# A change to a kernel

A Trainium2 kernel in Tile for eight cores. Each change is traced through the code before it is run; then its result is given, and at the end why.

## The inputs

From the reference program:

~~~python
D_MODEL = 1024
BATCH = 1
SEQ = 256
DEPTH = 1
SSM_WIDTH = D_MODEL // 2
SSM_GROUP = 16
SSM_GROUPS = SSM_WIDTH // SSM_GROUP
SSM_STATE = 64
DT_MIN = 1e-3
DT_MAX = 1e-1
ATTN_HEADS = 8
HEAD_DIM = 64
ATTN_WIDTH = ATTN_HEADS * HEAD_DIM
MOBA_BLOCK = 256
MOBA_TOPK = 3
Q_CHUNK = 16
D_FF = 4 * D_MODEL
RMS_EPS = 1e-6
NEG_INF = -1e30
IN_COLS = SSM_WIDTH + 3 * ATTN_WIDTH + 2 * D_MODEL
kernel_name = "hybrid_s5_moba_gated_block"
_drawn_inputs = setup_float32
def setup_float32(seed: int = 0) -> dict:
    key = jax.random.key(0)
    ks = jax.random.split(key, 24)
    f32 = jnp.float32
    def nrm(k, shape, scale):
        return jax.random.normal(k, shape, f32) * scale
    def gain(k):
        return 1.0 + 0.01 * jax.random.normal(k, (DEPTH, D_MODEL), f32)
    x = jax.random.normal(ks[0], (BATCH, SEQ, D_MODEL), f32)
    lam_re = -0.5 + 0.01 * jax.random.normal(ks[1], (DEPTH, SSM_GROUPS, SSM_STATE), f32)
    lam_im = (math.pi * jnp.arange(SSM_STATE, dtype=f32))[None, None, :] \
        + 0.01 * jax.random.normal(ks[2], (DEPTH, SSM_GROUPS, SSM_STATE), f32)
    log_dt = jax.random.uniform(ks[3], (DEPTH, SSM_GROUPS), f32,
                                minval=math.log(DT_MIN), maxval=math.log(DT_MAX))
    return {
        "x": x,
        "g_pre_mix": gain(ks[4]),
        "w_in": nrm(ks[5], (DEPTH, D_MODEL, IN_COLS), D_MODEL ** -0.5),
        "lam_re": lam_re,
        "lam_im": lam_im,
        "log_dt": log_dt,
        "b_re": nrm(ks[6], (DEPTH, SSM_GROUPS, SSM_STATE, SSM_GROUP), (2 * SSM_GROUP) ** -0.5),
        "b_im": nrm(ks[7], (DEPTH, SSM_GROUPS, SSM_STATE, SSM_GROUP), (2 * SSM_GROUP) ** -0.5),
        "c_re": nrm(ks[8], (DEPTH, SSM_GROUPS, SSM_GROUP, SSM_STATE), (2 * SSM_STATE) ** -0.5),
        "c_im": nrm(ks[9], (DEPTH, SSM_GROUPS, SSM_GROUP, SSM_STATE), (2 * SSM_STATE) ** -0.5),
        "d_skip": nrm(ks[10], (DEPTH, SSM_WIDTH), 1.0),
        "w_glu": nrm(ks[11], (DEPTH, SSM_WIDTH, SSM_WIDTH), SSM_WIDTH ** -0.5),
        "b_glu": nrm(ks[12], (DEPTH, SSM_WIDTH), 0.01),
        "w_branch_a": nrm(ks[13], (DEPTH, SSM_WIDTH, D_MODEL), SSM_WIDTH ** -0.5),
        "w_branch_b": nrm(ks[14], (DEPTH, ATTN_WIDTH, D_MODEL), ATTN_WIDTH ** -0.5),
        "w_out": nrm(ks[15], (DEPTH, D_MODEL, D_MODEL), D_MODEL ** -0.5),
        "g_post_mix": gain(ks[16]),
        "g_pre_ffn": gain(ks[17]),
        "w_ff1": nrm(ks[18], (DEPTH, D_MODEL, D_FF), D_MODEL ** -0.5),
        "w_ff2": nrm(ks[19], (DEPTH, D_FF, D_MODEL), D_FF ** -0.5),
        "g_post_ffn": gain(ks[20]),
    }
def setup_float32(seed=0):
    import zlib
    import numpy as np
    out = dict(_drawn_inputs(seed))
    spreads = {}
    factors = {'g_pre_mix': 5.971,
     'lam_re': 200.0,
     'b_glu': 62.422,
     'g_post_mix': 200.0,
     'g_pre_ffn': 200.0,
     'g_post_ffn': 200.0,
     'lam_im': 35.56,
     'log_dt': 40.056,
     'b_re': 50.28,
     'b_im': 50.416,
     'c_re': 50.008,
     'c_im': 49.168}
    for name, (base, spread) in spreads.items():
        noise = np.random.default_rng([zlib.crc32(name.encode()), seed]).standard_normal(out[name].shape)
        drawn = base * np.exp(spread * noise) if base else spread * noise
        out[name] = __import__('jax').numpy.asarray(drawn.astype(out[name].dtype))
    for name, factor in factors.items():
        out[name] = (out[name] * factor).astype(out[name].dtype)
    return out
def setup_inputs():
    return {k: jnp.asarray(v).astype(jnp.bfloat16) for k, v in setup_float32(0).items()}
~~~

## The kernel

This version passes the check below.

~~~python
import math
import concourse.bass as bass
from concourse import mybir
ALL = ("core_a", "core_b", "hbm")
BF = mybir.dt.bfloat16
F32 = mybir.dt.float32
F32R = mybir.dt.float32r
F16 = mybir.dt.float16
I32 = mybir.dt.int32
OP = mybir.AluOpType
ACTF = mybir.ActivationFunctionType
GROUP = [list(range(8))]
NEG = -1e30
EPS = 1e-6
MAGIC = 12582912.0
TWO_PI = 6.2831849
def input_shard_spec():
    cols = (None, None, ALL)
    return {
        "lam_re": (None, ALL, None),
        "lam_im": (None, ALL, None),
        "log_dt": (None, ALL),
        "b_re": (None, ALL, None, None),
        "b_im": (None, ALL, None, None),
        "c_re": (None, ALL, None, None),
        "c_im": (None, ALL, None, None),
        "d_skip": (None, ALL),
        "w_branch_a": cols,
        "w_branch_b": cols,
        "w_out": (None, ALL, None),
        "g_post_mix": (None, None),
        "w_ff1": cols,
        "w_ff2": (None, ALL, None),
    }
def kernel(tc, ins, outs):
    nc = tc.nc
    V, A, G, T, SP = nc.vector, nc.scalar, nc.gpsimd, nc.tensor, nc.sync
    out = outs[0][0]
    with (
        tc.sbuf_pool(name="sb", bufs=1) as sb,
        tc.psum_pool(name="ps", bufs=7) as psp,
        tc.psum_pool(name="pw", bufs=1) as pwp,
        tc.manual_schedule(),
    ):
        def bank(shape, dtype=F32, name="bank"):
            return psp.tile(shape, dtype, name=name, tag="bank")
        def t(shape, dtype=F32, name="t"):
            return sb.tile(shape, dtype, name=name, tag=name)
        def bc(ap, axis, shape):
            return ap.unsqueeze(axis).to_broadcast(shape)
        xn = t([128, 2, 1024], BF, "xn")
        xs = ins["x"][0].rearrange("(j t) d -> t j d", t=4)
        lr = t([128, 2], BF, "lr")
        li = t([128, 2], BF, "li")
        gpre_b = t([128, 8], BF, "gpre_b")
        ldt4 = t([128, 4], BF, "ldt4")
        bre = t([128, 2, 16], BF, "bre")
        bim = t([128, 2, 16], BF, "bim")
        A.preload_act_table(ACTF.Sin)
        cnat = t([64, 2, 64], BF, "cnat")
        SP.dma_start(out=xn[:, 0, :], in_=xs[0:2])
        SP.dma_start(out=xn[:, 1, :], in_=xs[2:4])
        A.dma_start(out=li[:], in_=ins["lam_im"][0].rearrange("(i g) p -> (g p) i", g=2))
        A.dma_start(out=lr[:], in_=ins["lam_re"][0].rearrange("(i g) p -> (g p) i", g=2))
        A.dma_start(out=bre[:], in_=ins["b_re"][0].rearrange("(i g) p h -> (g p) i h", g=2))
        A.dma_start(out=bim[:], in_=ins["b_im"][0].rearrange("(i g) p h -> (g p) i h", g=2))
        G.dma_start(out=ldt4[:], in_=ins["log_dt"][0:1].to_broadcast([128, 4]))
        G.dma_start(out=gpre_b[:], in_=ins["g_pre_mix"][0].rearrange("(p f) -> p f", f=8))
        pid = SP.partition_id()
        win = ins["w_in"][0].rearrange("(p f) (c n) -> p f c n", f=8, n=512)
        wqk = t([128, 8, 2, 64], BF, "wqk")
        wsv = t([128, 8, 2, 64], BF, "wsv")
        SP.dma_start(out=wsv[:], in_=win[:, :, 0:4:3, bass.ds(pid * 64, 64)])
        SP.dma_start(out=cnat[:, 0, :], in_=ins["c_re"][0].rearrange("g h p -> (g h) p"))
        SP.dma_start(out=cnat[:, 1, :], in_=ins["c_im"][0].rearrange("g h p -> (g h) p"))
        dsk_b = t([64, 1], BF, "dsk_b")
        SP.dma_start(out=dsk_b[:], in_=ins["d_skip"].rearrange("o c -> c o"))
        SP.dma_start(out=wqk[:], in_=win[:, :, 1:3, bass.ds(pid * 64, 64)])
        wing = ins["w_in"][0].rearrange("(p f) (c n) -> p f c n", f=8, n=1024)
        wg = t([128, 8, 2, 128], BF, "wg")
        SP.dma_start(out=wg[:], in_=wing[:, :, 2:4, bass.ds(pid * 128, 128)])
        wglu = t([128, 4, 512], BF, "wglu")
        SP.dma_start(out=wglu[:], in_=ins["w_glu"][0].rearrange("(p f) n -> p f n", f=4))
        bglu = t([128, 512], BF, "bglu")
        SP.dma_start(out=bglu[:], in_=ins["b_glu"][0:1].to_broadcast([128, 512]))
        wbb = t([128, 4, 128], BF, "wbb")
        SP.dma_start(out=wbb[:], in_=ins["w_branch_b"][0].rearrange("(p f) n -> p f n", f=4))
        wba = t([128, 4, 128], BF, "wba")
        SP.dma_start(out=wba[:], in_=ins["w_branch_a"][0].rearrange("(p f) n -> p f n", f=4))
        wo = t([128, 1024], BF, "wo")
        SP.dma_start(out=wo[:], in_=ins["w_out"][0])
        xo = t([128, 256], BF, "xo")
        gmo = t([128, 256], BF, "gmo")
        gfo = t([128, 256], BF, "gfo")
        gms = ins["g_post_mix"][0].rearrange("(c f) -> c f", c=4).unsqueeze(0).to_broadcast([32, 4, 256])
        gfs = ins["g_post_ffn"][0].rearrange("(c f) -> c f", c=4).unsqueeze(0).to_broadcast([32, 4, 256])
        for a in range(2):
            SP.dma_start(
                out=xo[64 * a : 64 * a + 64, :],
                in_=ins["x"][0, bass.ds(pid * 16 + 128 * a, 16), :].rearrange("t (c f) -> (t c) f", c=4),
            )
        SP.dma_start(out=gmo[:], in_=gms)
        SP.dma_start(out=gfo[:], in_=gfs)
        gpf_b = t([128, 2, 4], BF, "gpf_b")
        for b in range(2):
            SP.dma_start(
                out=gpf_b[:, b, :], in_=ins["g_pre_ffn"][0].rearrange("(c b p) -> b p c", b=2, p=128)[b]
            )
        w1 = t([128, 4, 2, 512], BF, "w1")
        w1s = ins["w_ff1"][0].rearrange("(c b p) n -> b p c n", b=2, p=128)
        w2 = t([128, 4, 1024], BF, "w2")
        w2s = ins["w_ff2"][0].rearrange("(m p) n -> p m n", p=128)
        warm = t([128, 512], BF, "warm")
        V.memset(warm[:], 0.0)
        warm_ps = pwp.tile([128, 512], F32, name="warm_ps")
        def warmup(n, cols=256):
            for _ in range(n):
                T.matmul(warm_ps[:, 0:cols], warm[:, 0:128], warm[:, 0:cols], start=True, stop=True)
        warmup(20)
        ident = t([128, 128], BF, "ident")
        V.memset(ident[:], 1.0)
        G.affine_select(ident[:], ident[:], [[-1, 128]], OP.is_equal, 0.0, base=0, channel_multiplier=1)
        mean128 = t([128, 128], BF, "mean128")
        V.memset(mean128[:], 1.0 / 128)
        mneg = t([128, 2], F32, "mneg")
        V.memset(mneg[:], -0.5)
        ecst = t([128, 2], F32, "ecst")
        V.memset(ecst[:], math.e)
        hpi = t([128, 1], F32, "hpi")
        V.memset(hpi[:], math.pi / 2)
        pcol = t([128, 1], I32, "pcol")
        mv_i = t([128, 72], I32, "mv_i")
        krow = t([128, 256], I32, "krow")
        G.iota(pcol[:], [[0, 1]], base=0, channel_multiplier=1)
        G.iota(mv_i[:, 0:8], [[1, 8]], base=0, channel_multiplier=0)
        G.iota(mv_i[:, 8:72], [[4, 64]], base=0, channel_multiplier=0)
        G.iota(krow[:], [[1, 4], [4, 64]], base=0, channel_multiplier=0)
        prow = t([128, 256], I32, "prow")
        G.iota(prow[:], [[1, 256]], base=0, channel_multiplier=0)
        ctb = t([128, 2, 192], BF, "ctb")
        G.memset(ctb[:], 0.0)
        mag = t([128, 5, 2], F32, "mag")
        V.memset(mag[:, 0, :], 1.0)
        st = t([128, 2, 2, 65], BF, "st")
        V.memset(st[:, :, :, 0:1], 0.0)
        rt = t([128, 2, 2, 64], F32, "rt")
        V.memset(rt[:, :, :, 0:1], 0.0)
        epsc = t([128, 2], F32, "epsc")
        V.memset(epsc[:, 0:1], EPS)
        pw = t([128, 2, 576], BF, "pw")
        V.memset(pw[:], 0.0)
        qw = t([128, 2, 576], BF, "qw")
        V.memset(qw[:], 0.0)
        identh = t([128, 128], F16, "identh")
        V.tensor_copy(identh[:], ident[:])
        qtok = t([128, 4], I32, "qtok")
        qtok_f = t([128, 4], F32, "qtok_f")
        V.tensor_scalar(qtok[:, 0:1], pcol[:], 31, 2, op0=OP.bitwise_and, op1=OP.logical_shift_left)
        V.tensor_scalar(qtok[:, 1:2], pcol[:], 5, None, op0=OP.logical_shift_right)
        V.tensor_scalar(qtok[:, 2:3], pcol[:], 16, None, op0=OP.bitwise_and)
        mv = t([128, 72], F32, "mv")
        V.tensor_copy(mv[:], mv_i[:])
        V.tensor_copy(qtok_f[:, 0:3], qtok[:, 0:3])
        cmask = t([128, 2], F32, "cmask")
        V.tensor_add(qtok_f[:, 0:1], qtok_f[:, 0:1], qtok_f[:, 1:2])
        V.tensor_scalar(cmask[:, 1:2], qtok_f[:, 2:3], 1.0 / 16, None, op0=OP.mult)
        V.tensor_scalar(qtok_f[:, 1:2], qtok_f[:, 0:1], 128.0, None, op0=OP.add)
        V.tensor_scalar(cmask[:, 0:1], cmask[:, 1:2], -1.0, 1.0, op0=OP.mult, op1=OP.add)
        ldt = t([128, 2], F32, "ldt")
        for g in range(2):
            V.tensor_copy(ldt[64 * g : 64 * g + 64, :], ldt4[64 * g : 64 * g + 64, g::2])
        def band(dst_name, src, width, msk):
            o_i = t([128, width], I32, dst_name + "_i")
            V.tensor_scalar(o_i[:], src, msk, None, op0=OP.bitwise_and)
            o_f = t([128, width], F32, dst_name)
            V.tensor_copy(o_f[:], o_i[:])
            return o_f
        dt = t([128, 2], F32, "dt")
        G.tensor_tensor(dt[:], ecst[:], ldt[:], OP.pow)
        limv = t([128, 2, 8], F32, "limv")
        for i in range(2):
            V.tensor_scalar(limv[:, i, :], mv[:, 0:8], li[:, i : i + 1], 1 / (2 * math.pi), op0=OP.mult, op1=OP.mult)
        d2 = t([128, 2], F32, "d2")
        V.tensor_mul(d2[:], li[:], li[:])
        mask = t([128, 2, 256], BF, "mask")
        for a in range(2):
            V.tensor_scalar(mask[:, a, :], krow[:], qtok_f[:, a : a + 1], NEG, op0=OP.is_gt, op1=OP.mult)
        ss = t([128, 2], F32, "ss")
        ms = t([128, 2], F32, "ms")
        rstd = t([128, 2], F32, "rstd")
        junk = t([128, 1024], BF, "junk")
        junk2 = t([128, 1024], BF, "junk2")
        A.activation(junk[:], xn[:, 0, :], ACTF.Square, accum_out=ss[:, 0:1])
        A.activation(junk2[:], xn[:, 1, :], ACTF.Square, accum_out=ss[:, 1:2])
        xs_ = t([128, 2, 1024], F16, "xs_")
        def mean(a):
            if a == 0:
                V.tensor_scalar(ms[:, 0:1], ss[:, 0:1], 1.0 / 1024, EPS, op0=OP.mult, op1=OP.add)
            else:
                A.activation(ms[:, 1:2], ss[:, 1:2], ACTF.Identity, bias=epsc[:, 0:1], scale=1.0 / 1024)
            G.tensor_tensor(rstd[:, a : a + 1], ms[:, a : a + 1], mneg[:, 0:1], OP.pow)
        def normed(a):
            V.tensor_scalar(xs_[:, a, :], xn[:, a, :], rstd[:, a : a + 1], None, op0=OP.mult)
        gpre = t([128, 8], F32, "gpre")
        args = t([128, 2, 8], F32, "args")
        V.tensor_mul(args[:], limv[:], bc(dt[:], 2, [128, 2, 8]))
        mean(0)
        ld = t([128, 2], F32, "ld")
        V.tensor_mul(ld[:], lr[:], dt[:])
        thd = t([128, 2], F32, "thd")
        V.scalar_tensor_tensor(thd[:], li[:], 1 / (2 * math.pi), dt[:], OP.mult, OP.mult)
        rns = t([128, 2, 8], F32, "rns")
        V.tensor_scalar(rns[:], args[:], MAGIC, MAGIC, op0=OP.add, op1=OP.subtract)
        den = t([128, 2], F32, "den")
        V.tensor_mul(den[:], lr[:], lr[:])
        V.tensor_sub(args[:], args[:], rns[:])
        V.tensor_add(den[:], den[:], d2[:])
        aabs = t([128, 2, 8], F32, "aabs")
        V.scalar_tensor_tensor(aabs[:], args[:], -1.0, args[:], OP.mult, OP.max)
        V.tensor_copy(gpre[:], gpre_b[:])
        rden = t([128, 2], F32, "rden")
        V.reciprocal(rden[:], den[:])
        G.tensor_tensor(mag[:, 1, :], ecst[:], ld[:], OP.pow)
        normed(0)
        mean(1)
        lrd = t([128, 2], F32, "lrd")
        lid = t([128, 2], F32, "lid")
        V.tensor_mul(lrd[:], lr[:], rden[:])
        V.tensor_mul(lid[:], li[:], rden[:])
        S3 = [128, 2, 16]
        bl = t([128, 2, 2, 16], F32, "bl")
        tm = t([128, 2, 2, 16], F32, "tm")
        V.tensor_mul(mag[:, 2, :], mag[:, 1, :], mag[:, 1, :])
        V.tensor_mul(bl[:, 0], bre[:], bc(lrd[:], 2, S3))
        V.tensor_mul(mag[:, 3:5, :], mag[:, 1:3, :], bc(mag[:, 2, :], 1, [128, 2, 2]))
        V.tensor_mul(tm[:, 0], bim[:], bc(lid[:], 2, S3))
        G.tensor_mul(bl[:, 1], bim[:], bc(lrd[:], 2, S3))
        G.tensor_mul(tm[:, 1], bre[:], bc(lid[:], 2, S3))
        G.tensor_sub(bl[:, 1], bl[:, 1], tm[:, 1])
        normed(1)
        V.tensor_add(bl[:, 0], bl[:, 0], tm[:, 0])
        xpa = bank([128, 4, 256], F16, "xpa")
        xpb = bank([128, 4, 256], F16, "xpb")
        xp = [xpa[:, k] for k in range(4)] + [xpb[:, k] for k in range(4)]
        for a in range(2):
            for k in (0, 4, 1, 5, 2, 6, 3, 7):
                T.transpose(xp[k][:, 128 * a : 128 * a + 128], xs_[:, a, k::8], identh[:])
            warmup(4, 128)
        trs = t([128, 2, 2, 8], F32, "trs")
        A.activation(trs[:, 0], args[:], ACTF.Sin, scale=TWO_PI)
        A.activation(trs[:, 1], aabs[:], ACTF.Sin, bias=hpi[:, 0:1], scale=-TWO_PI)
        xh = t([128, 8, 256], F16, "xh")
        def x_out(k, eng):
            if eng is A:
                A.activation(xh[:, k, :], xp[k], ACTF.Copy, scale=gpre[:, k : k + 1])
            else:
                V.tensor_scalar(xh[:, k, :], xp[k], gpre[:, k : k + 1], None, op0=OP.mult)
        arg0 = t([128, 2, 64], F32, "arg0")
        for i in range(2):
            A.activation(arg0[:, i, :], mv[:, 8:72], ACTF.Copy, scale=thd[:, i : i + 1])
        cexp = t([64, 2, 2, 64], BF, "cexp")
        for g in range(2):
            A.activation(cexp[:, :, g, :], cnat[:], ACTF.Copy, scale=cmask[0:64, g : g + 1])
        ct_ps = bank([128, 2, 64], BF, "ct_ps")
        for c in range(2):
            T.transpose(ct_ps[:, c, :], cexp[:, c].rearrange("p g q -> p (g q)"), ident[0:64, 0:64])
        ct = t([128, 2, 2, 32], F32, "ct")
        x_out(0, A)
        x_out(1, A)
        x_out(2, A)
        x_out(3, A)
        A.copy(ct[:, 0].rearrange("p i h -> p (i h)"), ct_ps[:, 0])
        A.mul(ct[:, 1].rearrange("p i h -> p (i h)"), ct_ps[:, 1], -1.0)
        ar = t([128, 2, 5], F32, "ar")
        ai = t([128, 2, 5], F32, "ai")
        wr = t([128, 2, 4], F32, "wr")
        wi = t([128, 2, 4], F32, "wi")
        magv = mag[:].rearrange("p m i -> p i m")
        V.tensor_mul(ar[:], magv, trs[:, 1, :, 0:5])
        V.tensor_mul(ai[:], magv, trs[:, 0, :, 0:5])
        V.tensor_sub(wr[:], ar[:, :, 1:5], ar[:, :, 0:4])
        V.tensor_sub(wi[:], ai[:, :, 1:5], ai[:, :, 0:4])
        S16 = [128, 2, 4, 16]
        tq = [t(S16, F32, f"tq{j}") for j in range(4)]
        b_r, b_i = bc(bl[:, 0], 2, S16), bc(bl[:, 1], 2, S16)
        w_r, w_i = bc(wr[:], 3, S16), bc(wi[:], 3, S16)
        def blk(tile_, c, lo, hi, off, width):
            v = tile_[lo:hi, c, :].rearrange("p (i s) -> p i s", i=2)[:, :, 0:256]
            return v.rearrange("p i (m x) -> p i m x", m=4)[:, :, :, off : off + width]
        def p_prod(c, eng):
            eng.tensor_tensor(tq[2 * c][:], w_r, (b_r, b_i)[c], OP.mult)
            eng.tensor_tensor(tq[2 * c + 1][:], w_i, (b_i, b_r)[c], OP.mult)
        def p_sum(c, eng):
            for g in range(2):
                lo, hi = 64 * g, 64 * g + 64
                eng.tensor_tensor(
                    blk(pw, c, lo, hi, 16 * g, 16),
                    tq[2 * c][lo:hi],
                    tq[2 * c + 1][lo:hi],
                    OP.subtract if c == 0 else OP.add,
                )
        arg = t([128, 2, 64], F32, "arg")
        rn2 = t([128, 2, 64], F32, "rn2")
        aabs2 = t([128, 2, 64], F32, "aabs2")
        p_prod(1, G)
        p_sum(1, G)
        p_prod(0, V)
        p_sum(0, V)
        x_out(4, V)
        x_out(5, V)
        x_out(6, V)
        x_out(7, V)
        V.tensor_scalar(rn2[:], arg0[:], MAGIC, MAGIC, op0=OP.add, op1=OP.subtract)
        V.tensor_sub(arg[:], arg0[:], rn2[:])
        V.scalar_tensor_tensor(aabs2[:], arg[:], -1.0, arg[:], OP.mult, OP.max)
        sv_ps = bank([64, 256], F32, "sv_ps")
        pT = t([128, 2, 2, 2, 128], BF, "pT")
        pt_ps = [bank([128, 2, 2, 128], BF, f"pt_ps{c}") for c in range(2)]
        qk_ps = bank([128, 256], F32, "qk_ps")
        def p_transpose(c):
            for i in range(2):
                for m in range(2):
                    b0 = 256 * i + 128 * m
                    T.transpose(pt_ps[c][:, i, m, :], pw[:, c, b0 : b0 + 128], ident[:])
        def sv_mm(ks):
            for k in ks:
                T.matmul(sv_ps[:], wsv[:, k, 0, :], xh[:, k, :], start=(k == 0), stop=(k == 7))
        sv_mm((0, 1))
        p_transpose(0)
        sv_mm((4, 2, 5, 6, 3, 7))
        p_transpose(1)
        cosb = t([128, 2, 64], F32, "cosb")
        sinb = t([128, 2, 64], F32, "sinb")
        nsinb = t([128, 2, 64], F32, "nsinb")
        A.copy(pT[:, 0], pt_ps[0][:])
        dsk = t([64, 1], F32, "dsk")
        dskd = t([64, 64], BF, "dskd")
        A.copy(dsk[:], dsk_b[:])
        A.activation(dskd[:], ident[0:64, 0:64], ACTF.Copy, scale=dsk[:, 0:1])
        ub2 = t([128, 256], BF, "ub2")
        ub = ub2[0:64, :]
        V.tensor_copy(ub, sv_ps[:])
        A.copy(pT[:, 1], pt_ps[1][:])
        A.activation(cosb[:], aabs2[:], ACTF.Sin, bias=hpi[:, 0:1], scale=-TWO_PI)
        A.activation(sinb[:], arg[:], ACTF.Sin, scale=TWO_PI)
        A.activation(nsinb[:], arg[:], ACTF.Sin, scale=-TWO_PI)
        V.tensor_copy(ub2[64:128, 64:256], ub2[0:64, 0:192])
        for c in range(2):
            V.tensor_copy(ctb[:, c].rearrange("p (i s) -> p i s", i=2)[:, :, 0:32], ct[:, c])
        def qk_mm(ks):
            for k in ks:
                T.matmul(
                    qk_ps[:], wqk[:, k].rearrange("p q c -> p (q c)"), xh[:, k, :], start=(k == 0), stop=(k == 7)
                )
        qk_mm(range(4))
        vv = bank([128, 2, 2, 64], F32, "vv")
        kw_ps = bank([64, 4, 64], F32, "kw_ps")
        for c in range(2):
            for i in range(2):
                for m in range(2):
                    T.matmul(
                        vv[:, i, c, :],
                        pT[:, c, i, m, :],
                        ub2[:, 192 - 128 * m : 256 - 128 * m],
                        start=(m == 0),
                        stop=(m == 1),
                    )
        qk_mm(range(4, 8))
        for c in range(2):
            G.tensor_copy(rt[:, :, c, 1:64], bc(mag[:, 4, :], 2, [128, 2, 63]))
        S4 = [128, 2, 4, 32]
        c_r, c_n = bc(ct[:, 0], 2, S4), bc(ct[:, 1], 2, S4)
        a_r1, a_i1 = bc(ar[:, :, 1:5], 3, S4), bc(ai[:, :, 1:5], 3, S4)
        tz = [t(S4, F32, f"tz{j}") for j in range(4)]
        t1 = t([128, 2, 2, 64], F32, "t1")
        t2 = t([128, 2, 2, 64], F32, "t2")
        ws_ = t([128, 2, 2, 64], F32, "ws_")
        u1 = t([128, 2, 2, 64], F32, "u1")
        u2 = t([128, 2, 2, 64], F32, "u2")
        flat = lambda x: x[:].rearrange("p i c j -> p (i c j)")
        G.tensor_mul(tz[0][:], a_r1, c_r)
        G.tensor_mul(tz[1][:], a_i1, c_n)
        V.tensor_mul(t1[:], vv[:], bc(cosb[:], 2, [128, 2, 2, 64]))
        V.tensor_mul(t2[:, :, 0, :], vv[:, :, 1, :], sinb[:])
        V.scalar_tensor_tensor(t2[:, :, 1, :], vv[:, :, 0, :], -1.0, sinb[:], OP.mult, OP.mult)
        V.tensor_add(t1[:], t1[:], t2[:])
        V.tensor_tensor_scan(flat(ws_), flat(rt), flat(t1), 0.0, OP.mult, OP.add)
        G.tensor_add(blk(qw, 0, 0, 128, 0, 32), tz[0][:], tz[1][:])
        G.tensor_mul(tz[2][:], a_r1, c_n)
        G.tensor_mul(tz[3][:], a_i1, c_r)
        G.tensor_sub(blk(qw, 1, 0, 128, 0, 32), tz[2][:], tz[3][:])
        V.tensor_mul(u1[:], ws_[:], bc(cosb[:], 2, [128, 2, 2, 64]))
        V.tensor_mul(u2[:, :, 0, :], ws_[:, :, 1, :], sinb[:])
        G.tensor_mul(u2[:, :, 1, :], ws_[:, :, 0, :], nsinb[:])
        V.tensor_sub(st[:, :, :, 1:65], u1[:], u2[:])
        p124 = band("p124", pcol[:], 1, 124)
        r124 = band("r124", prow[:, 0:128], 128, 124)
        p15 = band("p15", pcol[:], 1, 15)
        bsum = t([128, 128], F32, "bsum")
        V.tensor_scalar(bsum[:], r124[:], p124[:, 0:1], None, op0=OP.is_equal)
        V.tensor_scalar(p15[:], p15[:], 4.0, 127.0, op0=OP.mult, op1=OP.add)
        spread = t([128, 256], BF, "spread")
        V.tensor_scalar(spread[:], prow[:], p15[:, 0:1], None, op0=OP.is_equal)
        for d in range(4):
            for j, (i, c) in enumerate(((0, 0), (0, 1), (1, 0), (1, 1))):
                T.matmul(
                    kw_ps[:, d, :],
                    pw[:, c, 256 * i + 64 * d : 256 * i + 64 * d + 64],
                    ctb[:, c, 64 * i : 64 * i + 64],
                    start=(j == 0),
                    stop=(j == 3 and d > 0),
                )
            if d == 0:
                T.matmul(kw_ps[:, 0, :], ident[0:64, 0:64], dskd[:], start=False, stop=True)
        def halves(x):
            return x.rearrange("p a (t j) -> p t a j", t=4)
        def from_chunks(x):
            return x.rearrange("p (t a j) -> p t a j", t=4, a=2)
        qf = t([64, 2, 128], F32R, "qf")
        kf = t([64, 256], F32R, "kf")
        vn = t([128, 2, 64], BF, "vn")
        kw = t([64, 4, 64], BF, "kw")
        gt = []
        A.copy(halves(qf[:]), from_chunks(qk_ps[0:64, :]))
        A.copy(kf[:], qk_ps[64:128, :])
        A.copy(kw[:], kw_ps[:])
        A.preload_act_table(ACTF.Gelu_apprx_tanh)
        s_ps = [bank([128, 256], F32, f"s_ps{a}") for a in range(2)]
        for a in range(2):
            T.matmul(s_ps[a][:], ident[:], mask[:, a], start=True, stop=False)
        g_ps = []
        def gate_mm(q, ks):
            if len(g_ps) == q:
                g_ps.append(bank([128, 256], F32, f"g_ps{q}"))
            for k in ks:
                T.matmul(g_ps[q][:], wg[:, k, q, :], xh[:, k, :], start=(k == 0), stop=(k == 7))
        def gate_act(q):
            gh = t([128, 2, 128], F32, f"gh{q}")
            A.activation(halves(gh[:]), from_chunks(g_ps[q][:]), ACTF.Tanh, scale=0.5)
            gt.append(gh)
        gate_mm(0, range(8))
        y_ps = bank([64, 256], F32, "y_ps")
        for d in range(4):
            T.matmul(
                y_ps[:, 64 * d : 256],
                kw[:, d, :],
                ub[:, 0 : 256 - 64 * d],
                start=(d == 0),
                stop=True,
                skip_group_check=(d > 0),
            )
        gate_act(0)
        gl = []
        def glu_bias():
            b_ = bank([128, 2, 128], F32, "gl")
            pair = len(gl) % 2
            gl.append(b_)
            for u in range(2):
                T.matmul(b_[:, u, :], bglu[:, 2 * pair + u :: 4], mean128[:], start=(u == 0), stop=False, skip_group_check=True)
        pn = []
        for c in range(2):
            for i in range(2):
                for tt in range(4):
                    T.matmul(
                        y_ps[:, 64 * tt : 64 * tt + 64],
                        qw[:, c, 256 * i + 64 * tt : 256 * i + 64 * tt + 64],
                        st[:, i, c, 0:64],
                        start=False,
                        stop=True,
                        skip_group_check=True,
                    )
        ga = t([128, 2, 128], F32, "ga")
        gb = t([128, 2, 128], F32, "gb")
        mg = t([128, 2, 128], BF, "mg")
        def merged(a):
            V.tensor_tensor(
                mg[:, a, :].rearrange("p (j t) -> p t j", t=4),
                ga[:, a, :].rearrange("p (t j) -> p t j", t=4),
                gb[:, a, :].rearrange("p (t j) -> p t j", t=4),
                OP.add,
            )
        def mix(a, lo, width):
            b_ = bank([128, width], F32, "mx")
            T.matmul(b_[:], mg[:, a, :], wo[:, lo : lo + width], start=True, stop=True)
            return b_
        vall = t([128, 2, 4, 128], BF, "vall")
        yball = t([128, 2, 4, 128], BF, "yball")
        with tc.collective(replica_groups=GROUP, shared_outs=[vall[:], yball[:]], sems=4) as cc:
            rv, ry = cc.sems[0:2], cc.sems[2:4]
            def spread_out(dst, src, sems, a):
                return cc.remote_dma_broadcast_einops(
                    dst[:, a],
                    src[:, a],
                    remote_sem=sems[a],
                    repeat="R (q f) t -> S (R q) f t",
                    sizes=dict(q=16, f=4),
                )
            vs = t([64, 2, 128], BF, "vs")
            A.activation(halves(vs[:]), from_chunks(y_ps[:]), ACTF.Gelu_apprx_tanh)
            A.preload_act_table(ACTF.Exp)
            nv = [spread_out(vall, vs, rv, a) for a in range(2)]
            for a in range(2):
                T.matmul(s_ps[a][:], qf[:, a, :], kf[:], start=False, stop=True)
            v_ps = bank([128, 2, 64], F32, "v_ps")
            for a in range(2):
                for k in range(8):
                    T.matmul(
                        v_ps[:, a, :], xh[:, k, 128 * a : 128 * a + 128], wsv[:, k, 1, :], start=(k == 0), stop=(k == 7)
                    )
            gate_mm(1, range(5))
            glu_bias()
            nb = []
            for a in range(2):
                mx = t([128, 1], F32, f"mx{a}")
                V.reduce_max(mx[:], s_ps[a][:], axis=mybir.AxisListType.X)
                nb.append(t([128, 1], F32, f"nb{a}"))
                V.tensor_scalar(nb[a][:], mx[:], -0.125, None, op0=OP.mult)
            V.tensor_copy(vn[:], v_ps[:])
            for a in range(2):
                pe = t([128, 256], F32, f"pe{a}")
                sm = t([128, 1], F32, f"sm{a}")
                A.activation(pe[:], s_ps[a][:], ACTF.Exp, bias=nb[a][:, 0:1], scale=0.125, accum_out=sm[:, 0:1])
                pn.append((pe, sm))
            def load_w1(b, c0, n=2):
                G.memset(w1[0:1, c0 : c0 + n, b, 0:1], 0.0)
                SP.dma_start(out=w1[:, c0 : c0 + n, b, :], in_=w1s[b][:, c0 : c0 + n, :])
            def load_w2(m, n=1):
                G.memset(w2[0:1, m : m + n, 0:1], 0.0)
                SP.dma_start(out=w2[:, m : m + n, :], in_=w2s[:, m : m + n, :])
            load_w1(0, 0, 4)
            load_w1(1, 0)
            ya = t([128, 2, 4, 128], BF, "ya")
            tg = t([128, 2, 4, 128], BF, "tg")
            def glu(a, pair, us=(0, 1)):
                for u in us:
                    for f in range(4):
                        T.matmul(
                            gl[2 * a + pair][:, u, :],
                            wglu[:, f, 2 * pair + u :: 4],
                            vall[:, a, f, :],
                            start=False,
                            stop=(f == 3),
                            skip_group_check=True,
                        )
            def glu_act(a, pair):
                A.activation(tg[:, a, 2 * pair : 2 * pair + 2, :], gl[2 * a + pair][:], ACTF.Tanh, scale=0.5)
            def glu_mul(a, pair):
                f = slice(2 * pair, 2 * pair + 2)
                V.scalar_tensor_tensor(ya[:, a, f, :], tg[:, a, f, :], 1.0, vall[:, a, f, :], OP.add, OP.mult)
            pTs = t([128, 2, 2, 128], BF, "pTs")
            ybs = t([64, 2, 128], BF, "ybs")
            def probs(a):
                pe, sm = pn[a]
                rs = t([128, 1], F32, f"rs{a}")
                V.reciprocal(rs[:], sm[:])
                pn_ = t([128, 256], BF, f"pn{a}")
                V.tensor_scalar(pn_[:], pe[:], rs[:, 0:1], None, op0=OP.mult)
                return pn_
            def probs_t(a, pn_):
                for kk in range(2):
                    T.transpose(pT_ps[a][:, kk, :], pn_[:, 128 * kk : 128 * kk + 128], ident[:])
            def values(a):
                yb_ps = bank([64, 128], F32, "yb_ps")
                for kk in range(2):
                    T.matmul(yb_ps[:], vn[:, kk, :], pTs[:, a, kk, :], start=(kk == 0), stop=(kk == 1))
                return yb_ps
            def branch(w, src, a, name):
                b_ = bank([128, 128], F32, name)
                for f in range(4):
                    T.matmul(b_[:], w[:, f, :], src[:, a, f, :], start=(f == 0), stop=(f == 3))
                return b_
            def gated(dst, gate, src, a):
                V.scalar_tensor_tensor(dst[:, a, :], gate[:, a, :], 1.0, src[:], OP.add, OP.mult)
            cc.wait_inc(rv[0], nv[0], acquire=[vall[:, 0]])
            glu(0, 0)
            glu_bias()
            glu(0, 1)
            pT_ps = [bank([128, 2, 128], BF, f"pT_ps{a}") for a in range(2)]
            glu_act(0, 0)
            glu_act(0, 1)
            pns = [probs(0), probs(1)]
            probs_t(0, pns[0])
            gate_mm(1, range(5, 8))
            gate_act(1)
            V.tensor_copy(pTs[:, 0], pT_ps[0][:])
            probs_t(1, pns[1])
            V.tensor_copy(pTs[:, 1], pT_ps[1][:])
            yb = [values(0)]
            A.mul(ybs[:, 0], yb[0][:], 2.0)
            ny = [spread_out(yball, ybs, ry, 0)]
            glu_bias()
            cc.wait_inc(rv[1], nv[1], acquire=[vall[:, 1]])
            glu(1, 0, (0,))
            yb.append(values(1))
            A.mul(ybs[:, 1], yb[1][:], 2.0)
            ny.append(spread_out(yball, ybs, ry, 1))
            glu(1, 0, (1,))
            glu_mul(0, 0)
            glu_mul(0, 1)
            a0 = branch(wba, ya, 0, "a_ps0")
            glu_bias()
            cc.wait_inc(ry[0], ny[0], acquire=[yball[:, 0]])
            b0 = branch(wbb, yball, 0, "b_ps0")
            glu(1, 1)
            for pair in range(2):
                glu_act(1, pair)
            gated(ga, gt[0], a0, 0)
            glu_mul(1, 0)
            gated(gb, gt[1], b0, 0)
            merged(0)
            glu_mul(1, 1)
            load_w1(1, 2)
            load_w2(0)
            cc.wait_inc(ry[1], ny[1], acquire=[yball[:, 1]])
        def send(cc, sem, part, rcv, a, evac, scale):
            lo, hi = evac[0][2], evac[-1][2] + evac[-1][1].shape[1]
            for eng, src, at in evac:
                dst = part[:, a, at : at + src.shape[1]]
                if eng is A:
                    A.mul(dst, src, scale)
                else:
                    V.tensor_scalar(dst, src, scale, None, op0=OP.mult)
            n = cc.remote_dma_broadcast_einops(
                rcv[:, a, lo:hi],
                part[:, a, lo:hi],
                remote_sem=sem,
                rearrange="R (S t) f -> S (R t) f",
                sizes=dict(t=16),
            )
            return sem, n, rcv[:, a, lo:hi]
        def arrived(cc, sent):
            for sem in dict.fromkeys(s for s, _, _ in sent):
                cc.wait_inc(
                    sem, sum(i for s, i, _ in sent if s is sem), acquire=[ap for s, _, ap in sent if s is sem]
                )
        def half(a):
            return slice(64 * a, 64 * a + 64)
        def summed(rcv, a, bk, qs=range(4)):
            if not bk:
                bk.append(bank([128, 256], F32, "sum_ps"))
            m_ = 64 * (a + 1)
            for q in qs:
                off = 127 - 64 * a - q
                T.matmul(
                    bk[0][0:m_, :],
                    spread[:, off : off + m_],
                    rcv[:, a, 256 * q : 256 * q + 256],
                    start=(q == 0),
                    stop=(q == 3),
                )
            return bk[0][half(a), :]
        def square_sum(so, jk, src, rows, **kw_):
            A.activation(jk[rows, :], src, ACTF.Square, accum_out=so[rows, 0:1], **kw_)
        def token_sum(so, rows):
            p = bank([128, 1], F32, "ms_ps")
            T.matmul(p[0 : rows.stop, :], bsum[rows, 0 : rows.stop], so[rows, :], start=True, stop=True)
            return p
        def rsqrt(r, p, rows, scale=1.0 / 1024):
            A.activation(r[rows, :], p[rows, :], ACTF.Abs_reciprocal_sqrt, bias=epsc[rows, 0:1], scale=scale)
        mrcv = t([128, 2, 1024], BF, "mrcv")
        hall = t([128, 2, 2, 8, 64], BF, "hall")
        gpf = t([128, 2, 4], F32, "gpf")
        G.tensor_copy(gpf[:], gpf_b[:])
        with tc.collective(replica_groups=GROUP, shared_outs=[mrcv[:], hall[:]], sems=8) as cc:
            mpart = t([128, 2, 1024], BF, "mpart")
            b1 = branch(wbb, yball, 1, "b_ps1")
            mx = [mix(0, 256 * q, 256) for q in range(4)]
            n = [
                send(cc, cc.sems[q // 3], mpart, mrcv, 0, [(V if q == 2 else A, mx[q][:], 256 * q)], 0.25)
                for q in range(4)
            ]
            gated(gb, gt[1], b1, 1)
            A.preload_act_table_set("abs_reciprocal_sqrt_and_small")
            load_w2(1)
            a1 = branch(wba, ya, 1, "a_ps1")
            warmup(4)
            gated(ga, gt[0], a1, 1)
            merged(1)
            def mix_send1(qs):
                mx = [mix(1, 256 * q, 256) for q in qs]
                return [
                    send(cc, cc.sems[2 + q // 3], mpart, mrcv, 1, [((V, A)[q % 2], m_[:], 256 * q)], 0.25)
                    for q, m_ in zip(qs, mx)
                ]
            n += mix_send1((0, 1))
            M_ps = []
            def mix_sum(a):
                arrived(cc, (n[:4], n[4:])[a])
                M_ps.append(summed(mrcv, a, []))
            Mg = t([128, 256], F32, "Mg")
            jm = t([128, 256], BF, "jm")
            som = t([128, 1], F32, "som")
            rm = t([128, 1], F32, "rm")
            Mgb = t([128, 256], BF, "Mgb")
            rdiag = t([128, 64], BF, "rdiag")
            ho = t([128, 256], F32, "ho")
            hT = t([128, 2, 2, 64], BF, "hT")
            def mix_squares(a):
                r_ = half(a)
                square_sum(som, jm, M_ps[a], r_)
            def mix_gain(a):
                r_ = half(a)
                V.tensor_mul(Mgb[r_, :], M_ps[a], gmo[r_, :])
                V.tensor_mul(Mg[r_, :], M_ps[a], gmo[r_, :])
            def mix_rms(a):
                rsqrt(rm, token_sum(som, half(a)), half(a))
            nh = []
            h_banks = []
            def h_residual(a):
                r_ = half(a)
                h_banks.append(bank([128, 2, 64], F32, "h_ps"))
                for b in range(2):
                    T.matmul(
                        h_banks[a][:, b, :],
                        xo[r_, 128 * b : 128 * b + 128],
                        ident[r_, r_],
                        start=(b == 0),
                        stop=False,
                        skip_group_check=True,
                    )
            def h_send(a):
                r_ = half(a)
                V.tensor_scalar(rdiag[r_, :], ident[r_, r_], rm[r_, 0:1], None, op0=OP.mult)
                h_ps = h_banks[a]
                for b in range(2):
                    T.matmul(
                        h_ps[:, b, :],
                        Mgb[r_, 128 * b : 128 * b + 128],
                        rdiag[r_, :],
                        start=False,
                        stop=True,
                        skip_group_check=True,
                    )
                for b in range(2):
                    V.tensor_tensor(
                        hT[:, a, b].rearrange("p (t c) -> p t c", c=4),
                        h_ps[:, b].rearrange("p (t c) -> p t c", c=4),
                        gpf[:, b].unsqueeze(1).to_broadcast([128, 16, 4]),
                        OP.mult,
                    )
                    nh.append(
                        cc.remote_dma_broadcast_einops(
                            hall[:, a, b], hT[:, a, b], remote_sem=cc.sems[4 + 2 * a + b], repeat="R p n -> S p R n"
                        )
                    )
            f_ps = []
            def hall_wait(j):
                cc.wait_inc(cc.sems[4 + j], nh[j], acquire=[hall[:, j // 2, j % 2]])
            def ff1_mm(a, b, ms=range(4)):
                if len(f_ps) == a:
                    f_ps.append(bank([128, 4, 128], F32, f"f_ps{a}"))
                for m in ms:
                    for c in range(4):
                        T.matmul(
                            f_ps[a][:, m, :],
                            w1[:, c, b, 128 * m : 128 * m + 128],
                            hall[:, a, b].rearrange("p r (t c) -> p c r t", c=4)[:, c],
                            start=(b == 0 and m == 0 and c == 0),
                            stop=(b == 1 and c == 3),
                            skip_group_check=True,
                        )
            mix_sum(0)
            mix_squares(0)
            n += mix_send1((2, 3))
            mix_gain(0)
            h_residual(0)
            warmup(1)
            mix_rms(0)
            warmup(2)
            h_send(0)
            load_w2(2, 2)
            mix_sum(1)
            mix_squares(1)
            h_residual(1)
            warmup(3)
            mix_gain(1)
            mix_rms(1)
            warmup(1)
            hall_wait(0)
            ff1_mm(0, 0, (0, 1, 2))
            h_send(1)
            ff1_mm(0, 0, (3,))
            hall_wait(1)
            ff1_mm(0, 1)
            V.scalar_tensor_tensor(ho[:], Mg[:], rm[:, 0:1], xo[:], OP.mult, OP.add)
            for j in (2, 3):
                hall_wait(j)
        frcv = t([128, 2, 1024], BF, "frcv")
        oall = t([128, 8, 256], BF, "oall")
        orow = out.rearrange("(a r t) d -> a t r d", a=2, r=8)
        with tc.collective(replica_groups=GROUP, shared_outs=[frcv[:], oall[:]], sems=9) as cc:
            fsem, osem = cc.sems[0:5], cc.sems[5:9]
            hid = t([128, 2, 4, 128], BF, "hid")
            rl = t([128, 2, 4, 128], BF, "rl")
            def ff1_act(a):
                A.activation(rl[:, a], f_ps[a][:], ACTF.Relu)
                V.tensor_mul(hid[:, a], rl[:, a], rl[:, a])
            def ff2(a, lo, width):
                b_ = bank([128, width], F32, f"fx_{a}{lo}")
                for m in range(4):
                    T.matmul(b_[:], hid[:, a, m, :], w2[:, m, lo : lo + width], start=(m == 0), stop=(m == 3))
                return b_
            jf = t([128, 256], BF, "jf")
            sof = t([128, 1], F32, "sof")
            rf = t([128, 1], F32, "rf")
            soh = t([128, 1], F32, "soh")
            v2 = t([128, 1], F32, "v2")
            r2 = t([128, 1], F32, "r2")
            Fg = t([128, 256], F32, "Fg")
            ob = t([128, 256], BF, "ob")
            fpart = t([128, 2, 1024], BF, "fpart")
            ff1_act(0)
            square_sum(soh, jf, ho[:], slice(0, 128))
            ff1_mm(1, 0)
            ff1_mm(1, 1)
            ff1_act(1)
            hs_ps = token_sum(soh, slice(0, 128))
            V.tensor_scalar(v2[:], hs_ps[:], 1.0 / 1024, EPS, op0=OP.mult, op1=OP.add)
            V.reciprocal(r2[:], v2[:])
            fx = [ff2(0, 0, 512), ff2(0, 512, 512)]
            n = [
                send(cc, fsem[0], fpart, frcv, 0, [(V, fx[0][:], 0)], 1.0),
                send(cc, fsem[1], fpart, frcv, 0, [(A, fx[1][:], 512)], 1.0),
            ]
            fx = [ff2(1, 0, 512), ff2(1, 512, 256), ff2(1, 768, 128), ff2(1, 896, 128)]
            n.append(send(cc, fsem[2], fpart, frcv, 1, [(V, fx[0][:], 0)], 1.0))
            n.append(send(cc, fsem[3], fpart, frcv, 1, [(V, fx[1][:], 512)], 1.0))
            n.append(send(cc, fsem[3], fpart, frcv, 1, [(A, fx[2][:], 768)], 1.0))
            n.append(send(cc, fsem[4], fpart, frcv, 1, [(A, fx[3][:], 896)], 1.0))
            no = []
            F_bank = [[], []]
            F_ps = []
            def gain(a):
                r_ = half(a)
                V.scalar_tensor_tensor(Fg[r_, :], F_ps[a], r2[r_, 0:1], gfo[r_, :], OP.mult, OP.mult)
            def rms(a, p):
                rsqrt(rf, p, half(a))
            def out_send(a):
                r_ = half(a)
                V.scalar_tensor_tensor(ob[r_, :], Fg[r_, :], rf[r_, 0:1], ho[r_, :], OP.mult, OP.add)
                for u in range(2):
                    j = slice(64 * a + 32 * u, 64 * a + 32 * u + 32)
                    sem = osem[len(no)]
                    inc = cc.remote_dma_broadcast_einops(oall[j], ob[j], remote_sem=sem, repeat="R p f -> S p R f")
                    no.append((sem, inc, j))
            arrived(cc, n[:2])
            F_ps.append(summed(frcv, 0, F_bank[0]))
            square_sum(sof, jf, F_ps[0], half(0), scale=r2[half(0), 0:1])
            gain(0)
            arrived(cc, n[2:3])
            F_ps.append(summed(frcv, 1, F_bank[1], (0, 1)))
            arrived(cc, n[3:5])
            summed(frcv, 1, F_bank[1], (2,))
            rms(0, token_sum(sof, half(0)))
            arrived(cc, n[5:])
            summed(frcv, 1, F_bank[1], (3,))
            square_sum(sof, jf, F_ps[1], half(1), scale=r2[half(1), 0:1])
            out_send(0)
            gain(1)
            rms(1, token_sum(sof, half(1)))
            out_send(1)
            for sem, inc, j in no:
                cc.wait_inc(sem, inc, acquire=[oall[j]])
        for u, (sem, inc, j) in enumerate(no):
            a, t0, nt = j.start // 64, j.start % 64 // 4, (j.stop - j.start) // 4
            (SP, A)[u % 2].dma_start(
                out=orow[a][t0 : t0 + nt].rearrange("t r (c f) -> (t c) r f", c=4), in_=oall[j]
            )
~~~

## The check

Each version is built for the chip and then run in the instruction-level simulator with its race detector on. The run must end, and the outputs must be finite and agree with the reference within bounds. A version can fail by a data race, a semaphore race, a deadlock, NaN or inf, wrong values, a read of memory that it has not written, or a refusal by the build. The simulator fills memory that was never written with NaN and refuses most reads of bytes that still belong to an earlier tile. Tile gives a tile its slot at its first write; tiles of one tag take their slots in the order in which the code first writes them, while other ready work may be reordered; a deadlock over slots is found when the kernel is built.

## Change 1, to the kernel above

~~~diff
--- before.py
+++ after.py
@@ -106,6 +106,11 @@
             SP.dma_start(
                 out=gpf_b[:, b, :], in_=ins["g_pre_ffn"][0].rearrange("(c b p) -> b p c", b=2, p=128)[b]
             )
+        gpo = t([128, 256], BF, "gpo")
+        SP.dma_start(
+            out=gpo[:],
+            in_=ins["g_pre_ffn"][0].rearrange("(c f) -> c f", c=4).unsqueeze(0).to_broadcast([32, 4, 256]),
+        )
         w1 = t([128, 4, 2, 512], BF, "w1")
         w1s = ins["w_ff1"][0].rearrange("(c b p) n -> b p c n", b=2, p=128)
         w2 = t([128, 4, 1024], BF, "w2")
@@ -661,6 +666,8 @@
         hall = t([128, 2, 2, 8, 64], BF, "hall")
         gpf = t([128, 2, 4], F32, "gpf")
         G.tensor_copy(gpf[:], gpf_b[:])
+        gmp = t([128, 256], F32, "gmp")
+        G.tensor_mul(gmp[:], gmo[:], gpo[:])
         with tc.collective(replica_groups=GROUP, shared_outs=[mrcv[:], hall[:]], sems=8) as cc:
             mpart = t([128, 2, 1024], BF, "mpart")
             b1 = branch(wbb, yball, 1, "b_ps1")
@@ -673,16 +680,35 @@
             A.preload_act_table_set("abs_reciprocal_sqrt_and_small")
             load_w2(1)
             a1 = branch(wba, ya, 1, "a_ps1")
-            warmup(4)
+            x_ps = bank([128, 2, 2, 64], F32, "x_ps")
+            for a in range(2):
+                for b in range(2):
+                    T.matmul(
+                        x_ps[:, a, b, :],
+                        xo[half(a), 128 * b : 128 * b + 128],
+                        ident[half(a), half(a)],
+                        start=(a == 0 and b == 0),
+                        stop=True,
+                        skip_group_check=True,
+                    )
+            warmup(3)
             gated(ga, gt[0], a1, 1)
             merged(1)
-            def mix_send1(qs):
+            xT = t([128, 2, 2, 64], F32, "xT")
+            for a in range(2):
+                V.tensor_tensor(
+                    xT[:, a].rearrange("p b (t c) -> p b t c", c=4),
+                    x_ps[:, a].rearrange("p b (t c) -> p b t c", c=4),
+                    gpf[:].unsqueeze(2).to_broadcast([128, 2, 16, 4]),
+                    OP.mult,
+                )
+            def mix_send1(qs, engs):
                 mx = [mix(1, 256 * q, 256) for q in qs]
                 return [
-                    send(cc, cc.sems[2 + q // 3], mpart, mrcv, 1, [((V, A)[q % 2], m_[:], 256 * q)], 0.25)
-                    for q, m_ in zip(qs, mx)
+                    send(cc, cc.sems[2 + q // 3], mpart, mrcv, 1, [(eng, m_[:], 256 * q)], 0.25)
+                    for q, m_, eng in zip(qs, mx, engs)
                 ]
-            n += mix_send1((0, 1))
+            n += mix_send1((0, 1), (V, A))
             M_ps = []
             def mix_sum(a):
                 arrived(cc, (n[:4], n[4:])[a])
@@ -690,9 +716,10 @@
             Mg = t([128, 256], F32, "Mg")
             jm = t([128, 256], BF, "jm")
             som = t([128, 1], F32, "som")
-            rm = t([128, 1], F32, "rm")
             Mgb = t([128, 256], BF, "Mgb")
-            rdiag = t([128, 64], BF, "rdiag")
+            hm = t([128, 2, 64], F32, "hm")
+            rm = []
+            mT = []
             ho = t([128, 256], F32, "ho")
             hT = t([128, 2, 2, 64], BF, "hT")
             def mix_squares(a):
@@ -700,49 +727,37 @@
                 square_sum(som, jm, M_ps[a], r_)
             def mix_gain(a):
                 r_ = half(a)
-                V.tensor_mul(Mgb[r_, :], M_ps[a], gmo[r_, :])
+                V.tensor_mul(Mgb[r_, :], M_ps[a], gmp[r_, :])
                 V.tensor_mul(Mg[r_, :], M_ps[a], gmo[r_, :])
-            def mix_rms(a):
-                rsqrt(rm, token_sum(som, half(a)), half(a))
-            nh = []
-            h_banks = []
-            def h_residual(a):
-                r_ = half(a)
-                h_banks.append(bank([128, 2, 64], F32, "h_ps"))
+                mT.append(bank([128, 2, 64], F32, "mT"))
                 for b in range(2):
                     T.matmul(
-                        h_banks[a][:, b, :],
-                        xo[r_, 128 * b : 128 * b + 128],
+                        mT[a][:, b, :],
+                        Mgb[r_, 128 * b : 128 * b + 128],
                         ident[r_, r_],
                         start=(b == 0),
-                        stop=False,
-                        skip_group_check=True,
-                    )
-            def h_send(a):
-                r_ = half(a)
-                V.tensor_scalar(rdiag[r_, :], ident[r_, r_], rm[r_, 0:1], None, op0=OP.mult)
-                h_ps = h_banks[a]
-                for b in range(2):
-                    T.matmul(
-                        h_ps[:, b, :],
-                        Mgb[r_, 128 * b : 128 * b + 128],
-                        rdiag[r_, :],
-                        start=False,
                         stop=True,
                         skip_group_check=True,
                     )
+            def mix_rms(a):
+                r_ = half(a)
+                p = bank([128, 65], F32, "ms_ps")
+                T.matmul(p[:, 0:64], som[r_, :].to_broadcast([64, 128]), bsum[r_, r_], start=True, stop=False, skip_group_check=True)
+                T.matmul(p[:, 64:65], bsum[r_, :], som[r_, :], start=False, stop=True, skip_group_check=True)
+                rm.append(t([128, 65], F32, f"rm{a}"))
+                rsqrt(rm[a], p, slice(0, 128))
+            nh = []
+            def h_send(a):
+                V.tensor_tensor(hm[:], mT[a][:], rm[a][:, 0:64].unsqueeze(1).to_broadcast([128, 2, 64]), OP.mult)
                 for b in range(2):
-                    V.tensor_tensor(
-                        hT[:, a, b].rearrange("p (t c) -> p t c", c=4),
-                        h_ps[:, b].rearrange("p (t c) -> p t c", c=4),
-                        gpf[:, b].unsqueeze(1).to_broadcast([128, 16, 4]),
-                        OP.mult,
-                    )
+                    V.tensor_add(hT[:, a, b], hm[:, b], xT[:, a, b])
                     nh.append(
                         cc.remote_dma_broadcast_einops(
                             hall[:, a, b], hT[:, a, b], remote_sem=cc.sems[4 + 2 * a + b], repeat="R p n -> S p R n"
                         )
                     )
+                r_ = half(a)
+                V.scalar_tensor_tensor(ho[r_, :], Mg[r_, :], rm[a][r_, 64:65], xo[r_, :], OP.mult, OP.add)
             f_ps = []
             def hall_wait(j):
                 cc.wait_inc(cc.sems[4 + j], nh[j], acquire=[hall[:, j // 2, j % 2]])
@@ -761,28 +776,25 @@
                         )
             mix_sum(0)
             mix_squares(0)
-            n += mix_send1((2, 3))
+            n += mix_send1((2, 3), (A, A))
             mix_gain(0)
-            h_residual(0)
             warmup(1)
             mix_rms(0)
             warmup(2)
             h_send(0)
-            load_w2(2, 2)
+            load_w2(2)
             mix_sum(1)
             mix_squares(1)
-            h_residual(1)
-            warmup(3)
+            warmup(2)
             mix_gain(1)
+            hall_wait(0)
+            ff1_mm(0, 0, (0, 1))
             mix_rms(1)
-            warmup(1)
-            hall_wait(0)
-            ff1_mm(0, 0, (0, 1, 2))
+            ff1_mm(0, 0, (2, 3))
             h_send(1)
-            ff1_mm(0, 0, (3,))
+            load_w2(3)
             hall_wait(1)
             ff1_mm(0, 1)
-            V.scalar_tensor_tensor(ho[:], Mg[:], rm[:, 0:1], xo[:], OP.mult, OP.add)
             for j in (2, 3):
                 hall_wait(j)
         frcv = t([128, 2, 1024], BF, "frcv")
~~~

### Trace

**Step 1. The hunks in order.**
- Hunk 1: new SBUF tile `gpo` [128, 256] BF, loaded on SP from `g_pre_ffn`.
- Hunk 2: new `gmp` F32, written by `G.tensor_mul(gmp[:], gmo[:], gpo[:])`.
- Hunk 3: new PSUM tile `x_ps` [128, 2, 2, 64] F32 of tag "bank", filled by four matmuls; `warmup(4)` becomes 3; new `xT`, made by two Vector multiplies; `mix_send1` takes its engines as an argument.
- Hunk 4: `rm` becomes a list, `rdiag` goes, `hm` and `mT` arrive.
- Hunk 5: `mix_gain` multiplies by `gmp` and transposes into a bank `mT`; `mix_rms` fills a [128, 65] bank with two matmuls; `h_residual` goes; the compute in `h_send` is Vector work only, and `ho` is made per half.
- Hunk 6: the call order changes; `load_w2(2, 2)` splits in two; the late whole-tile `ho` line goes.

**Step 2. `gpo` and `gmp`.** Row 4t+c of `gpo` holds g[256c + f], by the same broadcast form as `gms`. `gpf[p, b, c]` is g[256c + 128b + p]. With f = 128b + p the two name the same gain. `gmp` is written on GpSimd from two SBUF tiles, which is legal, before `mix_gain` reads it. The new tiles add about 3.5 KiB per partition, and the large tiles are far from filling SBUF, so no sum is needed.

**Step 3. The four `x_ps` matmuls.** Per partition the tile is 2·2·64·4 = 1024 bytes, one bank. By hand:
- a=0, b=0: operands `xo[0:64, 0:128]` and `ident[0:64, 0:64]`, output columns 0–63, `start=True`.
- a=0, b=1: partitions 0–63, columns 64–127, `start=False`.
- a=1, b=0: operands `xo[64:128, 0:128]` and `ident[64:128, 64:128]`, columns 128–191, `start=False`.
- a=1, b=1: partitions 64–127, columns 192–255, `start=False`.

Are the accumulate bits right? The first matmul writes 128 partitions, so it clears the bits of the whole bank in all four quadrants. The other three find clear bits on their own columns and overwrite. In issue order the values are right.

Is issue order enough? The contraction is 64 rows. For a=0 the operands start at partition 0, so the matmuls sit in row tile 0; for a=1 they start at 64, so they sit in the other row tile. All four write all 128 output partitions, hence the same bank in the same four quadrants. The Trainium skill's PSUM page says that different row tiles cannot access one PSUM bank at the same time, that software must synchronise them, and that such writes raise a collision in one bank × quadrant. Its TensorE page says that matmuls at different row groups run concurrently, with starts about 4 ns apart. Disjoint columns do not help, since the page counts by bank and quadrant.

What stands between the second and third matmul? Nothing in the code: both are in the same loop nest on `T`, with no wait and no intervening instruction. Tile gives two TensorE instructions queue order only, which does not cover different row tiles in one tile. Each matmul streams 64 columns, so the a=1, b=0 write can overlap the a=0, b=1 write.

The removed code placed each half in its own bank: `h_banks.append(bank(...))` ran once per `a`, and inside it only rows `r_` were used. The merge into one `x_ps` removes that separation. This is an unordered conflict in one PSUM bank.

**Step 4. Do the other new PSUM tiles mix row tiles?** `mT[a]` is a bank per `a`, with rows `r_` throughout. In `mix_rms` both matmuls use `som[r_, :]` and `bsum[r_, ...]`, one row tile per bank. Neither mixes.

**Step 5. The `mix_rms` values.** The first matmul has stationary operand `som[r_]` broadcast to [64, 128] and moving operand `bsum[r_, r_]`: every output partition gets, at column n, the sum over n's group of four rows. The second writes column 64, whose bit was cleared by the first's `start=True` over all quadrants, so it overwrites. For partitions outside `r_`, column 64 is 0, and the reciprocal root of EPS gives 1000, which is finite and unused. `rsqrt` with `slice(0, 128)` covers [128, 65] on both sides. Whether a zero-step stationary operand is accepted is not stated by the Trainium skill; nothing printed forbids it.

**Step 6. `h_send`.** `hm` takes `mT[a]` from PSUM and `rm[a]` from SBUF, so one PSUM input only. The sum with `xT` gives M·gmo·gpf·r + x·gpf, the old (x + M·gmo·r)·gpf. `xT`'s multiply has free dimensions 2, 16, 4, with a zero step in the middle for `gpf`, the same shape of pattern as `b_r` in `p_prod` on Vector. `ho[r_]` reads `Mg`, `rm` and `xo`, all starting at the same partition. Both halves are written before `square_sum(soh, jf, ho[:], ...)`. `hm` is reused across halves, with Tile tracking the dependence.

**Step 7. Slots.** First writes: b1, mx0–3, a1, x_ps (seven), then q0, q1, sum0, q2, q3, mT0, ms0, sum1, mT1, f_ps0, ms1. If the seven slots were taken in turn, q0 would need b1, freed by `gated(gb, gt[1], b1, 1)`; ms0 would need x_ps, freed by the `xT` multiplies; f_ps0 would need sum0, freed by the square and `mix_gain(0)`. Every release is issued before the write that needs it, so no cycle appears.

**Step 8. Order across cores and loads.** `hall_wait(0)` now precedes `mix_rms(1)`. It needs each peer's `h_send(0)`, which comes earlier in every core's code, so no ring of waits forms. `sems[4 + 2a + b]` keep one send each. `w2` parts 0, 1, 2, 3 are each loaded once before `ff2`. No later line reads the old tile `rm` or `rdiag`.

**Step 9. Weighing.** Arithmetic, slots, semaphores and first writes hold. The one fault is step 3: matmuls from row tiles 0 and 64, issued back to back into the single bank of `x_ps`, with only queue order between them. It does not depend on data, and it comes before any wrong value could reach an output. The forecast is a race report on the PSUM bank.

Verdict before the run: it fails with a data race (chance of passing: 10 in 100).

### Result

The version failed with a data race.

~~~text
concourse.bass_interp.WorkerRaceCondition: Worker process crashed during simulation: 1 (exit code 1), 2 (exit code 1), 3 (exit code 1), 5 (exit code 1), 7 (exit code 1), 8 (exit code 1)
Worker 1 raised bass_rust.PsumBankConflict: PSUM bank conflict (core 0): PE WRITE(x_ps_730) and the earlier PE WRITE(x_ps_730) both use PSUM bank 2, partitions 0-31, and nothing orders them: the earlier instruction is PE instruction #440 and engine PE is only synchronized with PE instructions through #412. PSUM collision: two Tensor Engine matmuls from different row tiles (stationary operands at SBUF partitions 0 and 64, tiling mode 64x128) write the same PSUM bank quadrant (partitions 0-127 and 0-127) without ordering. The PE array runs different row tiles of one tiling mode concurrently; on  [cut]
Prior Instruction I-732 :  PE Matmult out=[dt.float32@x_ps_730_set+64:[[256, 128], [1, 64]]] in=[dt.bfloat16@ident_181_set:[[128, 64], [1, 64]], dt.bfloat16@xo_144_set+128:[[256, 64], [1, 128]]] start_tensor_calc=False stop_tensor_calc=True tile_size=(64, 128) tile_position=(0, 0) ldweights=False  layer=timed_kernel
Current Instruction I-733 :  PE Matmult out=[dt.float32@x_ps_730_set+128:[[256, 128], [1, 64]]] in=[dt.bfloat16@ident_181_set+8256:[[128, 64], [1, 64]], dt.bfloat16@xo_144_set+16384:[[256, 64], [1, 128]]] start_tensor_calc=False stop_tensor_calc=True tile_size=(64, 128) tile_position=(64, 0) ldweights=False  layer=timed_kernel
Prior Instruction Traceback:
File "kernel.py", line 686, in kernel
T.matmul(
Current Instruction Traceback:
File "kernel.py", line 686, in kernel
T.matmul(
(The other workers' error
~~~

## Trying a fix

Step 3 found this. Instructions I-732 and I-733 are its a=0, b=1 and a=1, b=0 matmuls, whose stationary `xo` operands start at partitions 0 and 64 under mode 64x128. Both write `x_ps` in bank 2; PE is synchronised only through #412, before #440. The message is cut after "concurrently; on".

~~~diff
--- before.py
+++ after.py
@@ -681,15 +681,14 @@
             load_w2(1)
             a1 = branch(wba, ya, 1, "a_ps1")
-            x_ps = bank([128, 2, 2, 64], F32, "x_ps")
-            for a in range(2):
-                for b in range(2):
-                    T.matmul(
-                        x_ps[:, a, b, :],
-                        xo[half(a), 128 * b : 128 * b + 128],
-                        ident[half(a), half(a)],
-                        start=(a == 0 and b == 0),
-                        stop=True,
-                        skip_group_check=True,
-                    )
+            x_ps = bank([128, 2, 128], F32, "x_ps")
+            for b in range(2):
+                T.matmul(
+                    x_ps[:, b, :],
+                    xo[:, 128 * b : 128 * b + 128],
+                    ident[:],
+                    start=(b == 0),
+                    stop=True,
+                    skip_group_check=True,
+                )
             warmup(3)
             gated(ga, gt[0], a1, 1)
@@ -699,5 +698,5 @@
                 V.tensor_tensor(
                     xT[:, a].rearrange("p b (t c) -> p b t c", c=4),
-                    x_ps[:, a].rearrange("p b (t c) -> p b t c", c=4),
+                    x_ps[:, :, half(a)].rearrange("p b (t c) -> p b t c", c=4),
                     gpf[:].unsqueeze(2).to_broadcast([128, 2, 16, 4]),
                     OP.mult,
~~~

Both matmuls now contract all 128 rows, so the bank has no second row tile. Output column 64a + j still holds row 64a + j of `xo`, because the rest of `ident` is zero. The tile stays at 1024 bytes and one slot, so the seven-slot order is unchanged. The reader takes the same [128, 2, 16, 4] shape. The main remaining risk is a hidden fault, such as the zero-step stationary `som` in `mix_rms`. Chance of passing: 85 in 100.

The patched version passed the check.

The run confirms that two full-row matmuls into `x_ps` pass the check and that the check finds no second fault behind the first; the patched version was not run on a chip. The patch cures the fault by leaving one row tile in the bank. It keeps the single bank, `xT` and the shorter `h_send`, and gives up only the per-half contraction: each product now also sums the zeros of `ident`. `mT` and `ms_ps` need no mending, with one row tile per bank.

## Why change 1 failed

The Trainium skill's PSUM page gives the deciding rule: different row tiles may not access one PSUM bank at the same time, and software must order them. Disjoint columns do not help, and PE queue order is not enough.

Before the change `h_residual(a)` took a bank per half, so the two row tiles never shared one.

A chip could go wrong too: that page reports error 1004 for such writes at four or more columns, and these have 64.

The trace in hindsight. Step 3 decided it, with the right pair: a=0, b=1 against a=1, b=0, with no wait between.

Step 5 left the zero-step stationary operand `som[r_, :].to_broadcast([64, 128])` open; the patched version keeps that line, so the build and the simulator accept it. Its run also supports the values, slots and order of steps 5 to 8.

To carry over. Before partial-row matmuls share a PSUM bank, check their tiling mode and the start partitions of their stationary operands: operands in different row tiles of one tiling mode, such as those starting at partitions 0 and 64 here, can run at once, and queue order alone does not protect a bank quadrant that both write.
